# A change to a kernel

A Trainium2 kernel in raw Bass. Each change is traced through the code before it is run; then its result is given, and at the end why.

## The inputs

From the reference program:

~~~python
D_MODEL = 2048
BATCH = 1
SEQ = 128
DEPTH = 1
DEC_BATCH = 1
DEC_SEQ = 512
PAST_LEN = 128
GRID_W = 64
A_HEADS = 16
A_KV_HEADS = 4
A_GROUP = A_HEADS // A_KV_HEADS
A_HEAD_DIM = 64
A_WIDTH = A_HEADS * A_HEAD_DIM
A_KV_WIDTH = A_KV_HEADS * A_HEAD_DIM
WINDOW = 128
BLOCK = 128
ROPE_BASE = 10000.0
M_HEADS = 4
M_HEAD_DIM = 256
M_WIDTH = M_HEADS * M_HEAD_DIM
M_CHUNK = 64
EPS = 1e-6
NEG_INF = -1e30
SPLITS = (A_WIDTH, A_KV_WIDTH, A_KV_WIDTH, A_WIDTH,
          M_WIDTH, M_WIDTH, M_WIDTH, M_WIDTH, M_WIDTH, 4 * M_HEADS,
          D_MODEL, D_MODEL)
IN_WIDTH = sum(SPLITS)
kernel_name = 'hybrid_mlstm_swa_diffusion_step'
_drawn_inputs = setup_inputs
def setup_inputs(seed: int = 0) -> dict:
    key = jax.random.key(seed)
    ks = jax.random.split(key, 20)
    f32 = jnp.float32
    def nrm(k, shape, scale=1.0):
        return jax.random.normal(k, shape, f32) * scale
    H = M_HEADS
    forget_bias = jnp.linspace(3.0, 6.0, H, dtype=f32)
    zeros_h = jnp.zeros((H,), f32)
    b_gates = nrm(ks[13], (DEPTH, 4 * H), 0.01) + jnp.concatenate([zeros_h, forget_bias, zeros_h, forget_bias])[None, :]
    return {
        'x_prompt': nrm(ks[0], (BATCH, SEQ, D_MODEL)),
        'x_sample': nrm(ks[1], (DEC_BATCH, DEC_SEQ, D_MODEL)),
        'cache_k': nrm(ks[2], (DEC_BATCH, DEPTH, PAST_LEN, A_KV_HEADS, A_HEAD_DIM)),
        'cache_v': nrm(ks[3], (DEC_BATCH, DEPTH, PAST_LEN, A_KV_HEADS, A_HEAD_DIM)),
        'state_C': nrm(ks[4], (DEC_BATCH, DEPTH, 2, M_HEADS, M_HEAD_DIM, M_HEAD_DIM), 0.1),
        'state_n': nrm(ks[5], (DEC_BATCH, DEPTH, 2, M_HEADS, M_HEAD_DIM), 0.1),
        'state_m': nrm(ks[6], (DEC_BATCH, DEPTH, 2, M_HEADS)),
        'c': nrm(ks[7], (DEC_BATCH, D_MODEL)),
        'c_ctx': nrm(ks[8], (D_MODEL,)),
        'w_ada': nrm(ks[9], (DEPTH, D_MODEL, 3 * D_MODEL), 0.5 * D_MODEL ** -0.5),
        'b_ada': nrm(ks[10], (DEPTH, 3 * D_MODEL), 0.02),
        'norm_pre_w': 1.0 + nrm(ks[11], (DEPTH, D_MODEL), 0.02),
        'norm_post_w': 1.0 + nrm(ks[12], (DEPTH, D_MODEL), 0.02),
        'w_in': nrm(ks[14], (DEPTH, D_MODEL, IN_WIDTH), D_MODEL ** -0.5),
        'b_gates': b_gates,
        'mlstm_norm_w': 1.0 + nrm(ks[15], (DEPTH, M_WIDTH), 0.02),
        'attn_sink': nrm(ks[16], (DEPTH, A_HEADS), 0.5),
        'w_proj_a': nrm(ks[17], (DEPTH, M_WIDTH, D_MODEL), M_WIDTH ** -0.5),
        'w_proj_b': nrm(ks[18], (DEPTH, A_WIDTH, D_MODEL), A_WIDTH ** -0.5),
        'w_out': nrm(ks[19], (DEPTH, D_MODEL, D_MODEL), D_MODEL ** -0.5),
    }
def setup_inputs(seed=0):
    import zlib
    import numpy as np
    out = dict(_drawn_inputs(seed))
    spreads = {}
    factors = {'state_n': 4.036,
     'state_m': 2.704,
     'norm_post_w': 24.817,
     'mlstm_norm_w': 24.791,
     'attn_sink': 33.924,
     'cache_k': 5.813,
     'cache_v': 4.86}
    for name, (base, spread) in spreads.items():
        noise = np.random.default_rng([zlib.crc32(name.encode()), seed]).standard_normal(out[name].shape)
        drawn = base * np.exp(spread * noise) if base else spread * noise
        out[name] = __import__('jax').numpy.asarray(drawn.astype(out[name].dtype))
    for name, factor in factors.items():
        out[name] = (out[name] * factor).astype(out[name].dtype)
    return out
~~~

## The kernel

This version passes the check below. Parts that the changes do not touch are left out, as marked.

~~~python
from contextlib import ExitStack
import numpy as np
import concourse.bass as bass
from concourse import mybir
F32 = mybir.dt.float32
F32R = mybir.dt.float32r
ALU = mybir.AluOpType
ACT = mybir.ActivationFunctionType
AX_X = mybir.AxisListType.X
P = 128
D = 2048
KT = D // P
LAT, CTX = 512, 128
TOK = LAT + CTX
HALF_TOK = TOK // 2
NB = LAT // P
A_HEADS, KV_HEADS, HD = 16, 4, 64
M_HEADS, MD = 4, 256
EPS = 1e-6
# ... lines 20 to 22 left out
COL_M = 2560
COL_SCAN = 7680
COL_MERGE = 7696
RB_K, RB_V, RB_Z = 8, 10, 12
# ... lines 27 to 42 stand in the diff
        t[:, C_BAND + 512 * i:C_BAND + 512 * i + P] = lo
        t[:, C_BAND + 512 * i + 256:C_BAND + 512 * i + 384] = hi
    pos = np.arange(LAT)
    freq = np.float32(10000.0) ** (-np.arange(16, dtype=np.float32) / np.float32(16))
    for d in range(P):
        at = (pos // 64 if d % 64 < 32 else pos % 64).astype(np.float32)
# ... lines 49 to 52 left out
class Chain:
    def __init__(self, eng, sem):
        self.eng, self.sem, self.n, self.i, self.per = eng, sem, 0, 0, 0
    def link(self, ins):
        ins.then_inc(self.sem, 1)
        self.n += 1
        self.eng.wait_ge(self.sem, self.n + self.per * self.i)
    def enter(self, i, per):
        self.start, self.i, self.per = self.n, i, per
# ... lines 62 to 65 left out
def hybrid_layer(nc, x_prompt, x_sample, cache_k, cache_v, state_C, state_n, state_m, c, c_ctx, w_ada, b_ada,
                 norm_pre_w, norm_post_w, w_in, b_gates, mlstm_norm_w, attn_sink, w_proj_a, w_proj_b, w_out,
                 constants, y_prompt, y_sample, new_k, new_v, new_C, new_n, new_m):
    proj = nc.dram_tensor("proj_dram", (RB_ALL * P, TOK), F32, kind="Internal").ap()
    rrow = nc.dram_tensor("rrow_dram", (2 * M_HEADS, TOK), F32, kind="Internal").ap()
    gsum = nc.dram_tensor("gsum_dram", (P, 2 * D), F32, kind="Internal").ap()
    w_in_v = w_in[0].rearrange("(k p) n -> p k n", p=P)
    w_ada_v = w_ada[0].rearrange("(k p) n -> p k n", p=P)
# ... lines 74 to 76 left out
    with ExitStack() as ctx:
        def sb(name, shape, dt=F32):
            return ctx.enter_context(nc.sbuf_tensor(name, shape, dt))
        def sem(name):
            return ctx.enter_context(nc.semaphore(name))
        bank = [ctx.enter_context(nc.psum_tensor(f"bank{i}", [P, 512], F32)) for i in range(8)]
        ab = bank[4:8]
        XH = sb("XH", [P, KT, TOK], F32R)
        XL = sb("XL", [P, KT, TOK], F32R)
        Y = sb("Y", [P, KT, TOK])
        RAW = sb("RAW", [P, 4, 1024])
# ... lines 88 to 98 stand in the diff
        COLS = sb("COLS", [P, 5, 100])
        COLH = sb("COLH", [P, 5, 4])
        M0B = sb("M0B", [P, 2, M_HEADS])
        M0H = sb("M0H", [P, 2])
        MNH = sb("MNH", [P, 2])
        ENM = sb("ENM", [P, 5, 2])
        DEN = sb("DEN", [P, 2])
        ZERO = sb("ZERO", [P, 8])
        HP = sb("HP", [P, 1])
# ... lines 108 to 113 stand in the diff
            cursor[0] += n
            assert cursor[0] <= 11500, cursor[0]
            v = WORK[:, at:at + n]
            return v.rearrange(shape, **kw) if shape else v
        GI, GF, GT, GB, GM = (work(TOK) for _ in range(5))
        BIAS = work(2)
# ... lines 120 to 129 stand in the diff
        band = [AC[:, C_BAND - C_PERM + 512 * i:C_BAND - C_PERM + 512 * (i + 1)] for i in range(3)]
        cos, sin = AC[:, C_COS - C_PERM:C_SIN - C_PERM], AC[:, C_SIN - C_PERM:C_END - C_PERM]
        QT = work(2 * TOK, "p (c t) -> p c t", c=2)
        ZT = work(2 * TOK, "p (c t) -> p c t", c=2)
# ... lines 134 to 180 left out
        SSQ = work(20, "p (b n) -> p b n", b=5)
        SQS = work(512)
        OR = Y[:, :, :].rearrange("p k t -> p (k t)").rearrange("p (b n) -> p b n", b=5)
        XT = OR
        rows_in, const_in, x_in, aconst_in = sem("rows_in"), sem("const_in"), sem("x_in"), sem("aconst_in")
# ... lines 186 to 198 stand in the diff
        scan_in, scan_t, scan_e, scan_ln, scan_rows, scan_stored = (
            sem(n) for n in ("scan_in", "scan_t", "scan_e", "scan_ln", "scan_rows", "scan_stored"))
        cols_psum, cols_done = sem("cols_psum"), sem("cols_done")
        pads_zero, att_in, prep_psum, roped, kv_out, kvo_ready, ez_done = (
            sem(n) for n in ("pads_zero", "att_in", "prep_psum", "roped", "kv_out", "kvo_ready", "ez_done"))
        s_psum, neg_max, probs, probs_t, probs_t_sb, o_psum, o_ready, ot_psum, yb_done = (
            sem(n) for n in ("s_psum", "neg_max", "probs", "probs_t", "probs_t_sb", "o_psum", "o_ready", "ot_psum",
                             "yb_done"))
        ones_col, ml_in, ml_gates_in, ml_vt, ml_vt_sb, ml_s, ml_pre, ml_decay, ml_p, ml_sp, ml_pp, ml_w, ml_qs, ml_kw = (
            sem(n) for n in ("ones_col", "ml_in", "ml_gates_in", "ml_vt", "ml_vt_sb", "ml_s", "ml_pre", "ml_decay", "ml_p",
# ... lines 209 to 214 left out
        sig_done, merged = sem("sig_done"), sem("merged")
        m_hi, m_lo, gw_psum, gw_done = sem("m_hi"), sem("m_lo"), sem("gw_psum"), sem("gw_done")
        o_copied, o_sq, o_ms, o_root, o_y, stored = (
            sem(n) for n in ("o_copied", "o_sq", "o_ms", "o_root", "o_y", "stored"))
        xr_in = [sem(f"xr_in{i}") for i in range(5)]
        act_chain, dve_chain, pool_chain = sem("act_chain"), sem("dve_chain"), sem("pool_chain")
        block = ctx.enter_context(nc.Block())
        @block.sync
        def _(sp):
            sp.dma_start(CK[:, :], constants[:, 0:C_PERM]).then_inc(const_in, 16)
# ... lines 225 to 242 stand in the diff
                sp.dma_start(RAW[:, slot, :].rearrange("p (k n) -> p k n", k=k), src).then_inc(raw_in[slot], 16)
            def in_tile(t, i, col):
                for x in range(2):
# ... lines 246 to 259 stand in the diff
                sp.dma_start(AR[:, q % 2, :].rearrange("p (k n) -> p k n", k=2),
# ... lines 261 to 273 stand in the diff
            sp.wait_ge(gada_used, 32)
# ... lines 275 to 280 stand in the diff
                sp.wait_ge(kv_out, 32 * g + 16)
                rows = proj[bass.ds(HD * g + RB_K * P, HD), :]
                for e in range(2):
                    sp.dma_start(KK[HD * e:HD * e + HD, P:P + LAT], rows[:, 0:LAT]).then_inc(att_in, 16)
                sp.dma_start(QT, proj[bass.ds(256 * g, 256), :].rearrange("(c p) t -> p c t", p=P)).then_inc(att_in, 16)
                for e in range(2):
                    sp.dma_start(KK[HD * e:HD * e + HD, 768:896], rows[:, LAT:TOK]).then_inc(att_in, 16)
                    sp.dma_start(CKG[:, HD * e:HD * e + HD], cache_k[0, 0, :, g, :]).then_inc(att_in, 16)
                sp.dma_start(VVT[0:HD, :], proj[bass.ds(HD * g + RB_V * P, HD), :]).then_inc(att_in, 16)
# ... lines 290 to 293 left out
            with sp.Fori(0, 4) as g:
                for k in range(L1_TILES):
                    col = COL_MERGE + P * k + 2 * P * g if k < 2 else COL_M + P * (k - 2) + 10 * P * g
# ... lines 297 to 344 left out
            for b in range(5):
                sp.wait_ge(o_y, b + 1)
                dst = y_sample[0, b * P:(b + 1) * P, :] if b < NB else y_prompt[0]
                sp.dma_start(dst, OR[:, b, :]).then_inc(stored, 16)
# ... lines 349 to 352 left out
        def _(pool):
            chain = Chain(pool, pool_chain)
            nc.gpsimd.memset(HP[:, :], -0.5).then_inc(mnull, 1)
# ... lines 356 to 374 stand in the diff
                at = 32 * (r // 8)
                pool.dma_start(BIAS[at:at + 4, col:col + 1],
                               b_gates[0, r:r + 4].rearrange("(p o) -> p o", o=1)).then_inc(scan_in, 16)
            for r in range(2):
                pool.dma_start(M0R[32 * r:32 * r + 4, :],
                               state_m[0, 0, r].rearrange("(p o) -> p o", o=1)).then_inc(scan_in, 16)
# ... lines 381 to 394 stand in the diff
                        end = TOK - 1 if r == 0 else LAT
                        pool.dma_start(rrow[4 * r:4 * r + 4, :], GF[at:at + 4, :]).then_inc(scan_stored, 16)
                        pool.dma_start(new_m[0, 0, r].rearrange("(p o) -> p o", o=1),
# ... lines 398 to 404 stand in the diff
            chain.link(nc.gpsimd.memset(KK[:, 0:P], 0.0))
            nc.gpsimd.memset(KK[:, P + LAT:2 * P + LAT], 0.0).then_inc(pads_zero, 1)
            with pool.Fori(0, KV_HEADS) as g:
# ... lines 408 to 443 left out
            for b in range(5):
                if b == 3:
                    pool.wait_ge(lo_done, 2 * T_END)
                src = x_sample[0, b * P:(b + 1) * P, :] if b < NB else x_prompt[0]
                pool.dma_start(XRB[b], src).then_inc(xr_in[b], 16)
            pool.wait_ge(o_ms, 1)
            nc.gpsimd.tensor_tensor(RSTD[:, :], SS[:, :], HP[:, 0:1].to_broadcast([P, 5]), ALU.pow).then_inc(o_root, 1)
        @block.scalar
# ... lines 452 to 464 stand in the diff
                                               bank[2 * (t % 2) + n][:, 0:HALF_TOK], ACT.Copy)
                ins.then_inc(out_ready, 1)
            chain = Chain(act, act_chain)
            def sigmoid(out, z):
                chain.link(nc.scalar.activation(out, z, ACT.Exp, scale=-1.0))
                chain.link(nc.scalar.activation(out, out, ACT.Ln, bias=1.0))
# ... lines 471 to 499 stand in the diff
                    nc.scalar.activation(GB[0:36, :], GB[0:36, :], ACT.Ln, bias=1.0).then_inc(scan_ln, 1)
            with act.Fori(0, 4) as ch:
                for k in range(4):
# ... lines 503 to 505 left out
            with act.Fori(0, KV_HEADS) as kv:
# ... lines 507 to 516 left out
                def copy_pt(u):
# ... lines 518 to 520 left out
                    lo, cols = (P, 512) if u < 2 else (0, 512) if u < 8 else (0, P)
# ... lines 522 to 538 left out
            with act.Fori(0, M_HEADS) as h:
                chain.enter(h, 4)
                def decays():
                    act.wait_ge(ml_pre, h + 1)
                    for r in range(2):
                        for i in range(NB):
                            lo = p_at(r, i, i)
# ... lines 546 to 589 left out
            def out_squares(n, nst):
                for b in range(5):
# ... lines 592 to 594 left out
                    nc.scalar.activation(SQS, bank[b][:, :], ACT.Square,
                                         accum_out=SSQ[:, b, bass.ds(n + nst, 1)]).then_inc(o_sq, 1)
# ... lines 597 to 609 left out
        def _(dve):
            chain = Chain(dve, dve_chain)
            V = nc.vector
            def lo(i, per, gs):
                dve.wait_ge(hi_done, per * i + (gs + 1))
                V.tensor_tensor(WL[:, gs % 2, :], RAW[:, gs % 4, :], WH[:, gs % 2, :].bitcast(F32),
                                ALU.subtract).then_inc(lo_done, 1)
            dve.wait_ge(silu_e, 1)
# ... lines 618 to 663 stand in the diff
                    chain.link(V.tensor_scalar(GI[R, :], GI[R, :], BIAS[R, 0:1], None, ALU.add))
                    chain.link(V.tensor_scalar(GT[R, :], GF[R, :], BIAS[R, 1:2], None, ALU.add))
                    V.scalar_tensor_tensor(GB[R, :], GT[R, :], -1.0, GT[R, :], ALU.mult, ALU.min).then_inc(scan_t, 1)
                    dve.wait_ge(scan_ln, 1)
                    chain.link(V.scalar_tensor_tensor(GT[R, :], GT[R, :], 0.0, GB[R, :], ALU.min, ALU.subtract))
                    for r in range(2):
                        at = slice(32 * r, 32 * r + 4)
                        for c0, c1 in ((0, LAT), (LAT, TOK)):
                            cs = slice(c0, c1) if r == 0 else slice(c1 - 1, c0 - 1 if c0 else None, -1)
                            first = M0R[at, :] if c0 == 0 else 0.0
                            V.tensor_tensor_scan(GB[at, cs], GT[at, cs], GT[at, cs], 0.0, ALU.add, ALU.bypass)
                            chain.link(V.tensor_tensor_scan(GM[at, cs], GT[at, cs], GI[at, cs], first, ALU.add, ALU.max))
                    for r in range(2):
                        at = slice(32 * r, 32 * r + 4)
                        V.tensor_tensor(TA[at, :], GI[at, :], GB[at, :], ALU.subtract)
# ... lines 679 to 692 stand in the diff
                            acc = GACC[:, v, bass.ds(512 * ch, 512)]
                            at = 2 * q + k + 16 * v
                            ins = V.scalar_tensor_tensor(acc, AR[:, q % 2, 512 * k:512 * k + 512], VC[:, at:at + 1],
                                                         acc, ALU.mult, ALU.add)
                        if k == 0:
# ... lines 698 to 703 stand in the diff
                chain.enter(kv, PER_KV)
                def prepare():
                    dve.wait_ge(prep_psum, kv + 1)
# ... lines 707 to 899 left out
            def merge(i, u):
# ... lines 901 to 903 left out
                for gi in range(2):
                    for n in range(2):
                        cs = slice(n * HALF_TOK, (n + 1) * HALF_TOK)
# ... lines 907 to 921 left out
            def out_copy(n, nst):
                dve.wait_ge(w_used, 8 * n + (2 * T_OUT + 8 * nst + 8))
                for b in range(5):
                    cs = bass.ds(512 * n + 512 * nst, 512)
                    V.tensor_tensor(OR[:, b, cs], bank[b][:, :], GW[:, b // NB, cs], ALU.mult).then_inc(o_copied, 1)
            def gate_rows(j):
                dve.wait_ge(gw_psum, j + 1)
                cs = slice(512 * (j % 4), 512 * (j % 4) + 512)
# ... lines 930 to 948 left out
            for b in range(5):
                dve.wait_ge(xr_in[b], 16)
                V.scalar_tensor_tensor(OR[:, b, :], OR[:, b, :], RSTD[:, b:b + 1], XRB[b],
                                       ALU.mult, ALU.add).then_inc(o_y, 1)
        @block.tensor
        def _(pe):
            def transpose(out, in_, k=P):
                return pe.transpose(out, in_, ident[0:k, 0:k])
            pe.wait_ge(const_in, 16)
            pe.wait_ge(rows_in, 16 * 5)
# ... lines 959 to 999 stand in the diff
                for k in range(8):
                    if k_wait is not None:
                        pe.wait_ge(k_wait, k0 + k + 1)
                    for wi, (w, x) in enumerate(((wh, XH), (wh, XL), (wl, XH))):
                        for n in range(2):
                            ins = pe.matmul(banks[n][:, 0:HALF_TOK], w[:, k, :],
                                            x[:, k0 + k, n * HALF_TOK:(n + 1) * HALF_TOK],
# ... lines 1007 to 1032 stand in the diff
                def prepare():
                    pe.wait_ge(att_in, 11 * 16 * kv + 11 * 16)
                    pe.wait_ge(yb_done, 10 * kv + 1)
# ... lines 1036 to 1041 left out
                def scores(u):
# ... lines 1043 to 1049 left out
                    for e in range(2):
                        at = slice(HD * e, HD * e + HD)
# ... lines 1052 to 1218 left out
def kernel(**inputs):
# ... lines 1220 to 1223 left out
    for name in _INS:
        a = np.ascontiguousarray(inputs[name])
        arrays[f"in_{name}_dram"] = a
        args.append(nc.dram_tensor(f"in_{name}_dram", a.shape, mybir.dt.from_np(a.dtype), kind="ExternalInput").ap())
    arrays["constants_dram"] = shape_constants()
    args.append(nc.dram_tensor("constants_dram", (P, C_END), F32, kind="ExternalInput").ap())
    for i, shape in enumerate(_OUTS):
        args.append(nc.dram_tensor(f"out_{i}_dram", shape, F32, kind="ExternalOutput").ap())
# ... lines 1232 to 1234 left out
~~~

## The check

Each version is built for the chip and then run in the instruction-level simulator with its race detector on. The run must end, and the outputs must be finite and agree with the reference within bounds. A version can fail by a data race, a semaphore race, a deadlock, NaN or inf, wrong values, a read of memory that it has not written, or a refusal by the build. The simulator fills memory that was never written with NaN and refuses most reads of bytes that still belong to an earlier tile. The race detector takes semaphore waits and drains, with what follows from them, as order. Queue order serves between TensorE's matmuls and transposes, except in the row-tile case below; on another engine it does not order a compute instruction's write after an earlier compute instruction's read, whatever the distance. It also counts as data races, when nothing orders them, two engines on one PSUM bank and 32-partition quadrant, reads included; two matmuls from different row tiles of one tiling mode into one bank and quadrant; and two Pool instructions in which different Q7 cores both read or both write the same 16 partitions, the cores being counted from each operand's start partition. A wait on an engine's compute instruction covers its earlier compute instructions. Most reads of SBUF or PSUM bytes last written under another tensor's name are refused, padding included.

## Change 1, to the kernel above

~~~diff
--- before.py
+++ after.py
@@ -27,16 +27,33 @@
 RB_MQ, RB_MK, RB_MV, RB_MO, RB_MZ = 20, 28, 36, 44, 52
 RB_SCAN, RB_GA, RB_GB = 60, 61, 77
 RB_ALL = 93
-T_L0, T_L1, T_L2, T_MERGE, T_OUT, T_END = 5, 21, 69, 93, 109, 125
+T_L0, T_L1, T_L2, T_MERGE, T_OUT, T_END = 2, 18, 66, 90, 106, 122
 L1_TILES, L2_TILES = 12, 6
-ADA_USES = 16
-C_IDENT, C_TRIF, C_TRIB, C_PERM, C_BAND, C_COS, C_SIN, C_END = 0, 128, 256, 384, 512, 2048, 2560, 3072
+START_RAW, START_W = 6, 4
+START = []
+for _j in range(8):
+    START += [("ada", _j, _q) for _q in range(8)]
+    if _j >= 2:
+        START.append(("tiles", _j - 2, 0))
+START += [("tiles", 6, 0), ("tiles", 7, 0)]
+N_START = len(START)
+def start_at(kind, j, q=0):
+    return START.index((kind, j, q))
+def start_w(g):
+    return g % START_W if g < N_START - 2 else g - (N_START - 2)
+def start_w_free(g):
+    return max((p for p in range(g) if start_w(p) == start_w(g)), default=-1) + 1
+def start_raw_count(g):
+    return sum(16 if START[p][0] == "ada" else 32 for p in range(g % START_RAW, g + 1, START_RAW))
+WIDE_FREE = max(p for p in range(N_START) if start_w(p) >= 2) + 1
+C_IDENT, C_TRIF, C_TRIB, C_SEL, C_PERM, C_BAND, C_COS, C_SIN, C_END = 0, 128, 256, 384, 392, 520, 2056, 2568, 3080
 def shape_constants():
     t = np.zeros((P, C_END), np.float32)
     row, col = np.arange(P)[:, None], np.arange(P)[None, :]
     t[:, C_IDENT:C_IDENT + P] = row == col
     t[:, C_TRIF:C_TRIF + P] = np.where(row <= col, 0.0, NEG)
     t[:, C_TRIB:C_TRIB + P] = np.where(row >= col, 0.0, NEG)
+    t[0:4, C_SEL:C_SEL + 2] = np.array([[1, 0], [0, 1], [1, 0], [0, 1]], np.float32)
     t[:, C_PERM:C_PERM + P] = np.where(col % 32 < 16, -1.0 * (row == col + 16), 1.0 * (row == col - 16))
     left, right, full = np.where(col >= row, 0.0, NEG), np.where(col <= row, 0.0, NEG), np.full((P, P), NEG)
     for i, (lo, hi) in enumerate(((full, right), (left, right), (left, full))):
@@ -88,11 +105,12 @@
         WH = sb("WH", [P, 2, 1024], F32R)
         WL = sb("WL", [P, 2, 1024], F32R)
         OUTS = sb("OUTS", [P, 2, TOK])
-        CK = sb("CK", [P, 384])
+        CK = sb("CK", [P, C_PERM])
         ROWS = sb("ROWS", [88, P])
         VC = sb("VC", [P, 88])
         MODS = sb("MODS", [P, 32, 2])
         SCL = sb("SCL", [P, KT, 2])
+        CS = sb("CS", [P, KT, 4], F32R)
         ONES = sb("ONES", [P, P])
         SS = sb("SS", [P, 5])
         RSTD = sb("RSTD", [P, 5])
@@ -108,6 +126,7 @@
         WORK = sb("WORK", [P, 11500])
         ident = CK[:, 0:P]
         tri = [CK[:, P:2 * P], CK[:, 2 * P:3 * P]]
+        sel = CK[0:4, C_SEL:C_SEL + 2]
         cursor = [0]
         def work(n, shape=None, **kw):
             at = cursor[0]
@@ -120,10 +139,17 @@
         M0R = work(1)
         TA = work(TOK)
         AR = work(2048, "p (s n) -> p s n", s=2)
-        SQ = AR.rearrange("p s n -> p (s n)")
-        MR = work(1024, "p (u n) -> p u n", u=2)
+        MR = work(512)
+        SCN = work(TOK)
         cursor[0] = 11500 - 2 * D
         GACC = work(2 * D, "p (v n) -> p v n", v=2)
+        SQ = GACC[:, 0, :]
+        XTG = WORK[:, 0:4 * TOK].rearrange("p (k t) -> p k t", k=4)
+        start_raw = [RAW[:, s, :] for s in range(4)] + [AR[:, s, :] for s in range(2)]
+        wide_h = XH[:, 12:16, :].rearrange("p k t -> p (k t)")
+        wide_l = XL[:, 12:16, :].rearrange("p k t -> p (k t)")
+        start_wh = [WH[:, 0, :], WH[:, 1, :], wide_h[:, 0:1024], wide_h[:, 1024:2048]]
+        start_wl = [WL[:, 0, :], WL[:, 1, :], wide_l[:, 0:1024], wide_l[:, 1024:2048]]
         cursor[0] = 0
         AC = work(C_END - C_PERM)
         perm = AC[:, 0:P]
@@ -186,13 +212,18 @@
         m0_in, mnull = sem("m0_in"), sem("mnull")
         raw_in = [sem(f"raw_in{i}") for i in range(4)]
         gada_in = [sem(f"gada_in{i}") for i in range(2)]
-        mr_zero = sem("mr_zero")
-        silu_e, silu_done, rows_t, vc_done = sem("silu_e"), sem("silu_done"), sem("rows_t"), sem("vc_done")
-        ada_used, ada_row, ada_t, ada_out = sem("ada_used"), sem("ada_row"), sem("ada_t"), sem("ada_out")
+        start_in = [sem(f"start_in{i}") for i in range(START_RAW)]
+        start_hi, start_lo, start_used = sem("start_hi"), sem("start_lo"), sem("start_used")
+        tiles_done, tiles_out, scan_spilled = (sem(n) for n in ("tiles_done", "tiles_out", "scan_spilled"))
+        tiles_spilled = [sem(f"tiles_spilled{i}") for i in range(2)]
+        silu_e, silu_done, rows_t, vc_done, cs_done = (
+            sem(n) for n in ("silu_e", "silu_done", "rows_t", "vc_done", "cs_done"))
+        ada_row, ada_t, ada_out = sem("ada_row"), sem("ada_t"), sem("ada_out")
         gada_used, gacc_init, gacc_stored = sem("gada_used"), sem("gacc_init"), sem("gacc_stored")
         gacc_zero, gs_in, ones_set = sem("gacc_zero"), sem("gs_in"), sem("ones_set")
         sq_done, ms_done, rstd_done, xn_done = sem("sq_done"), sem("ms_done"), sem("rstd_done"), sem("xn_done")
-        scl_done, xt_psum, u_done, u_hi, u_lo = sem("scl_done"), sem("xt_psum"), sem("u_done"), sem("u_hi"), sem("u_lo")
+        scl_done, xt_psum, xt_out = sem("scl_done"), sem("xt_psum"), sem("xt_out")
+        u_done, u_hi, u_lo = sem("u_done"), sem("u_hi"), sem("u_lo")
         hi_done, lo_done, w_used = sem("hi_done"), sem("lo_done"), sem("w_used")
         out_ready = sem("out_ready")
         spilled = [sem(f"spilled{i}") for i in range(2)]
@@ -225,18 +256,27 @@
             for r0, src, n in ((0, c[0], 16), (16, c_ctx, 16), (32, norm_pre_w[0], 16), (48, b_ada[0, 0:4096], 32),
                                (80, mlstm_norm_w[0], 8)):
                 sp.dma_start(ROWS[r0:r0 + n, :], src.rearrange("(r p) -> r p", p=P)).then_inc(rows_in, 16)
-            def ada_chunk(ch):
-                for q in range(8):
-                    if not (isinstance(ch, int) and q < 4):
-                        sp.wait_ge(ada_used, 8 * ch + (q - 3))
-                    sp.dma_start(RAW[:, q % 4, :].rearrange("p (k n) -> p k n", k=2),
-                                 w_ada_v[:, 2 * q:2 * q + 2, bass.ds(512 * ch, 512)]).then_inc(raw_in[q % 4], 16)
-            ada_chunk(0)
+            def start_load(g):
+                kind, j, q = START[g]
+                s = g % START_RAW
+                if g >= START_RAW:
+                    sp.wait_ge(start_lo, g - START_RAW + 1)
+                if kind == "ada":
+                    col = 512 * (j // 2) + D * (j % 2)
+                    sp.dma_start(start_raw[s].rearrange("p (k n) -> p k n", k=2),
+                                 w_ada_v[:, 2 * q:2 * q + 2, col:col + 512]).then_inc(start_in[s], 16)
+                else:
+                    dst = start_raw[s][:, 0:768].rearrange("p (k n) -> p k n", k=2)
+                    sp.dma_start(dst[:, :, 0:256], w_in_v[:, 2 * j:2 * j + 2, 0:256]).then_inc(start_in[s], 16)
+                    sp.dma_start(dst[:, :, 256:384], w_in_v[:, 2 * j:2 * j + 2, COL_SCAN:COL_SCAN + P])\
+                        .then_inc(start_in[s], 16)
+            for g in range(4):
+                start_load(g)
             for b in range(5):
                 src = x_sample[0, b * P:(b + 1) * P, :] if b < NB else x_prompt[0]
                 sp.dma_start(XT[:, b, :], src).then_inc(x_in, 16)
-            with sp.Fori(1, 8) as ch:
-                ada_chunk(ch)
+            for g in range(4, N_START):
+                start_load(g)
             def w_half(g_base, g, slot, src, k=8):
                 if g_base is not None:
                     sp.wait_ge(lo_done, g_base)
@@ -246,14 +286,13 @@
                     g = 2 * t + x
                     slot = g % 4
                     if isinstance(i, int) and g + i < 4:
-                        sp.wait_ge(ada_used, 64 + g - 3)
+                        sp.wait_ge(start_lo, max(p for p in range(N_START) if p % START_RAW == slot) + 1)
                         lo = None
                     else:
                         lo = 2 * i + (g - 3)
                     w_half(lo, g, slot, w_in_v[:, 8 * x:8 * x + 8, bass.ds(col, P)])
-            in_tile(0, 0, COL_SCAN)
-            for t in range(1, T_L0):
-                in_tile(t, 0, P * (t - 1))
+            for t in range(T_L0):
+                in_tile(t, 0, P * (t + 2))
             def gada_half(ch, q):
                 if not (isinstance(ch, int) and q < 2):
                     sp.wait_ge(gada_used, 8 * ch + (q - 1))
@@ -261,13 +300,13 @@
                              w_ada_v[:, 2 * q:2 * q + 2, bass.ds(512 * ch + 4096, 512)]).then_inc(gada_in[q % 2], 16)
             def l0_body(ch):
                 for k in range(4):
-                    in_tile(T_L0 + k, 4 * ch, 512 * ch + P * (T_L0 - 1 + k))
+                    in_tile(T_L0 + k, 4 * ch, 512 * ch + P * (4 + k))
                     gada_half(ch, 2 * k)
                     gada_half(ch, 2 * k + 1)
-            sp.wait_ge(sq_done, 5)
+            sp.wait_ge(start_lo, N_START)
             l0_body(0)
             sp.wait_ge(scan_stored, 16 * 4)
-            sp.wait_ge(cols_done, 1)
+            sp.wait_ge(scan_rows, 1)
             sp.dma_start(AC, constants[:, C_PERM:C_END]).then_inc(aconst_in, 16)
             with sp.Fori(1, 4) as ch:
                 l0_body(ch)
@@ -275,6 +314,9 @@
             sp.dma_start(gsum, GACC.rearrange("p v n -> p (v n)")).then_inc(gacc_stored, 16)
             def attention_loads(g):
                 sp.wait_ge(gacc_stored, 16)
+                sp.wait_ge(cols_done, 1)
+                for i in range(2):
+                    sp.wait_ge(tiles_spilled[i], 16)
                 sp.wait_ge(spilled[0], 16 * ((T_L1 + 1) // 2))
                 sp.wait_ge(spilled[1], 16 * (T_L1 // 2))
                 sp.wait_ge(yb_done, 10 * g + 1)
@@ -356,19 +398,12 @@
             for n, (s, used) in enumerate(((yb_done, 1), (kv_out, 16), (ml_ya, 1), (ml_state_out, 16),
                                            (merged, 1), (o_sq, 1))):
                 nc.gpsimd.memset(ZERO[:, n:n + 1], 0.0).then_inc(s, used)
-            nc.gpsimd.memset(MR, 0.0).then_inc(mr_zero, 1)
             pool.dma_start(M0B[:, :, :].rearrange("p r h -> p (r h)"),
                            state_m[0, 0].rearrange("r h -> (r h)").partition_broadcast(P)).then_inc(m0_in, 16)
             def spill(t, i, row):
                 pool.wait_ge(out_ready, i + (t + 1))
                 pool.dma_start(proj[bass.ds(row * P, P), :], OUTS[:, t % 2, :]).then_inc(spilled[t % 2], 16)
             nc.gpsimd.memset(ONES[:, :], 1.0).then_inc(ones_set, 1)
-            nc.gpsimd.memset(GACC, 0.0).then_inc(gacc_zero, 1)
-            pool.wait_ge(gacc_zero, 1)
-            for v in range(2):
-                pool.dma_start(GACC[0:1, v, :], b_ada[0:1, 4096:6144]).then_inc(gacc_init, 16)
-            for a in (GI, GF, TA):
-                chain.link(nc.gpsimd.memset(a[0:100, :], 0.0))
             chain.link(nc.gpsimd.memset(BIAS[0:36, :], 0.0))
             chain.link(nc.gpsimd.memset(M0R[0:36, :], 0.0))
             for r, tile, col in ((0, GI, 0), (4, GF, 1), (8, GI, 0), (12, GF, 1)):
@@ -381,14 +416,26 @@
             pool.wait_ge(mnull, 1)
             pool.wait_ge(ms_done, 1)
             nc.gpsimd.tensor_tensor(RSTD[:, :], SS[:, :], HP[:, 0:1].to_broadcast([P, 5]), ALU.pow).then_inc(rstd_done, 1)
-            spill(0, 0, RB_SCAN)
-            pool.wait_ge(spilled[0], 16)
+            pool.wait_ge(sq_done, 5)
+            nc.gpsimd.memset(GACC, 0.0).then_inc(gacc_zero, 1)
+            pool.wait_ge(gacc_zero, 1)
+            for v in range(2):
+                pool.dma_start(GACC[0:1, v, :], b_ada[0:1, 4096:6144]).then_inc(gacc_init, 16)
+            pool.wait_ge(u_lo, KT)
+            for a in (GI, GF, TA):
+                chain.link(nc.gpsimd.memset(a[0:100, :], 0.0))
+            for i in range(2):
+                pool.wait_ge(tiles_out, i + 1)
+                pool.dma_start(proj[i * P:(i + 1) * P, :], OUTS[:, i, :]).then_inc(tiles_spilled[i], 16)
+            pool.wait_ge(tiles_out, 3)
+            pool.dma_start(proj[RB_SCAN * P:RB_SCAN * P + 16, :], SCN[0:16, :]).then_inc(scan_spilled, 16)
+            pool.wait_ge(scan_spilled, 16)
             for r, tile in ((0, GI), (4, GF), (8, GI), (12, GF)):
                 at = 32 * (r // 8)
                 pool.dma_start(tile[at:at + 4, :], proj[RB_SCAN * P + r:RB_SCAN * P + r + 4, :]).then_inc(scan_in, 16)
-            for t in range(1, T_L0):
-                spill(t, 0, t - 1)
-                if t == 2:
+            for t in range(T_L0):
+                spill(t, 0, t + 2)
+                if t == 0:
                     pool.wait_ge(scan_rows, 1)
                     for r in range(2):
                         at = 32 * r
@@ -398,7 +445,7 @@
                                        GM[at:at + 4, end:end + 1]).then_inc(scan_stored, 16)
             with pool.Fori(0, 4) as ch:
                 for k in range(4):
-                    spill(T_L0 + k, 4 * ch, 4 * ch + (T_L0 - 1 + k))
+                    spill(T_L0 + k, 4 * ch, 4 * ch + (4 + k))
             pool.wait_ge(gacc_stored, 16)
             pool.wait_ge(scan_stored, 16 * 4)
             pool.wait_ge(cols_done, 1)
@@ -452,13 +499,20 @@
         def _(act):
             def hi(i, per, gs):
                 slot = gs % 4
-                act.wait_ge(raw_in[slot], 4 * per * i + 16 * (ADA_USES + gs // 4 + 1))
-                if not (isinstance(i, int) and gs < 2):
+                act.wait_ge(raw_in[slot], 4 * per * i + 16 * (gs // 4 + 1))
+                if isinstance(i, int) and per * i + gs < 2:
+                    if gs == 0:
+                        act.wait_ge(start_used, N_START - 1)
+                    else:
+                        act.wait_ge(tiles_done, 3)
+                else:
                     act.wait_ge(w_used, per * i + (gs - 1))
                 nc.scalar.activation(WH[:, gs % 2, :], RAW[:, slot, :], ACT.Copy).then_inc(hi_done, 1)
             def evac(i, t):
                 act.wait_ge(w_used, 2 * i + (2 * t + 2))
-                if not (isinstance(i, int) and t + i < 2):
+                if isinstance(i, int) and t + i < 2:
+                    act.wait_ge(tiles_spilled[t], 16)
+                else:
                     act.wait_ge(spilled[t % 2], 8 * i + 16 * (t // 2))
                 for n in range(2):
                     ins = nc.scalar.activation(OUTS[:, t % 2, n * HALF_TOK:(n + 1) * HALF_TOK],
@@ -471,29 +525,66 @@
                 return nc.scalar.activation(out, out, ACT.Exp, scale=-1.0)
             act.wait_ge(rows_in, 16 * 5)
             nc.scalar.activation(OUTS[0:32, 0, 0:P], ROWS[0:32, :], ACT.Sigmoid).then_inc(silu_e, 1)
-            for b in range(5):
-                act.wait_ge(x_in, 16 * 5)
-                if b:
-                    act.wait_ge(sq_done, b)
-                nc.scalar.activation(SQ, XT[:, b, :], ACT.Square, accum_out=SS[:, b:b + 1]).then_inc(sq_done, 1)
-            act.wait_ge(scl_done, 1)
-            for k in range(KT):
-                act.wait_ge(xt_psum, k + 1)
-                if k >= 2:
-                    act.wait_ge(u_lo, k - 1)
-                nc.scalar.activation(OUTS[:, k % 2, 0:LAT], bank[2 * (k % 2)][:, :], ACT.Identity,
+            def start_hi_part(g):
+                kind, j, q = START[g]
+                s, n = g % START_RAW, 1024 if kind == "ada" else 768
+                act.wait_ge(start_in[s], start_raw_count(g))
+                if start_w_free(g):
+                    act.wait_ge(start_used, start_w_free(g))
+                nc.scalar.activation(start_wh[start_w(g)][:, 0:n], start_raw[s][:, 0:n], ACT.Copy).then_inc(start_hi, 1)
+            def transposed_x(c, f):
+                act.wait_ge(xt_psum, 5 * c + f + 1)
+                if c:
+                    act.wait_ge(u_lo, 4 * c)
+                if f < 4:
+                    ins = nc.scalar.activation(XTG[:, f, 0:LAT], bank[7][:, :], ACT.Copy)
+                else:
+                    ins = nc.scalar.activation(XTG[:, :, LAT:TOK], bank[7][:, :].rearrange("p (k t) -> p k t", k=4), ACT.Copy)
+                ins.then_inc(xt_out, 1)
+            def modulate(c, i):
+                k = 4 * c + i
+                act.wait_ge(scl_done, c + 1)
+                act.wait_ge(xt_out, 5 * c + 5)
+                nc.scalar.activation(XTG[:, i, 0:LAT], XTG[:, i, 0:LAT], ACT.Identity,
                                      bias=MODS[:, k, 0:1], scale=SCL[:, k, 0:1])
-                nc.scalar.activation(OUTS[:, k % 2, LAT:TOK], bank[2 * (k % 2) + 1][:, 0:CTX], ACT.Identity,
+                nc.scalar.activation(XTG[:, i, LAT:TOK], XTG[:, i, LAT:TOK], ACT.Identity,
                                      bias=MODS[:, k, 1:2], scale=SCL[:, k, 1:2]).then_inc(u_done, 1)
-                if k == 8:
-                    hi(0, 0, 0)
-            act.wait_ge(u_lo, KT)
+            def tiles_evac(i):
+                act.wait_ge(tiles_done, i + 1)
+                for n in range(2):
+                    cs = slice(n * HALF_TOK, (n + 1) * HALF_TOK)
+                    out, rows = (OUTS[:, i, cs], slice(0, P)) if i < 2 else (SCN[0:16, cs], slice(0, 16))
+                    ins = nc.scalar.activation(out, bank[2 * i + n][rows, 0:HALF_TOK], ACT.Copy)
+                ins.then_inc(tiles_out, 1)
+            for g in range(N_START):
+                kind, j, q = START[g]
+                if g == 4:
+                    for b in range(5):
+                        act.wait_ge(x_in, 16 * 5)
+                        if b:
+                            act.wait_ge(sq_done, b)
+                        nc.scalar.activation(SQ, XT[:, b, :], ACT.Square, accum_out=SS[:, b:b + 1]).then_inc(sq_done, 1)
+                if g == N_START - 1:
+                    for i in range(4):
+                        modulate(3, i)
+                start_hi_part(g)
+                for c in range(4):
+                    for f in range(5):
+                        if g == start_at("ada", 2 * c + 1, 2 + f) + 2:
+                            transposed_x(c, f)
+                    for i in range(4):
+                        if c < 3 and g == start_at("ada", 2 * c + 2, 4 + i):
+                            modulate(c, i)
+            hi(0, 0, 0)
+            tiles_evac(0)
+            tiles_evac(1)
             hi(0, 0, 1)
+            tiles_evac(2)
             for t in range(1, T_L0):
                 hi(0, 0, 2 * t)
                 evac(0, t - 1)
                 hi(0, 0, 2 * t + 1)
-                if t == 2:
+                if t == 1:
                     act.wait_ge(scan_t, 1)
                     nc.scalar.activation(GB[0:36, :], GB[0:36, :], ACT.Exp).then_inc(scan_e, 1)
                     act.wait_ge(scan_e, 1)
@@ -618,46 +709,73 @@
             V.tensor_tensor(ROWS[0:32, :], ROWS[0:32, :], OUTS[0:32, 0, 0:P], ALU.mult).then_inc(silu_done, 1)
             dve.wait_ge(rows_t, 1)
             V.tensor_copy(VC[:, :], bank[7][:, 0:88]).then_inc(vc_done, 1)
-            dve.wait_ge(sq_done, 5)
-            V.tensor_scalar(SS[:, :], SS[:, :], 1.0 / D, EPS, ALU.mult, ALU.add).then_inc(ms_done, 1)
-            dve.wait_ge(rstd_done, 1)
-            for b in range(5):
-                V.tensor_scalar(XT[:, b, :], XT[:, b, :], RSTD[:, b:b + 1], None, ALU.mult).then_inc(xn_done, 1)
-            def mod_row(i, u):
-                dve.wait_ge(ada_used, 16 * i + 8 * (u + 1))
-                V.tensor_copy(MR[0:2, u, :], bank[4 + u][0:2, :]).then_inc(ada_row, 1)
-            def mod_columns(i, c):
-                dve.wait_ge(ada_t, 2 * i + (c + 1))
-                V.tensor_copy(MODS[:, bass.ds(8 * i + 4 * c, 4), :],
-                              bank[6 + c % 2][:, :].rearrange("p (n v) -> p n v", v=P)[:, :, 0:2]).then_inc(ada_out, 1)
-            dve.wait_ge(mr_zero, 1)
-            mod_row(0, 0)
-            mod_row(0, 1)
-            mod_columns(0, 0)
-            with dve.Fori(1, 4) as i:
-                for u in range(2):
-                    mod_row(i, u)
-                    mod_columns(i, u - 1)
-            mod_columns(0, 7)
-            dve.wait_ge(ada_out, 8)
+            dve.wait_ge(vc_done, 1)
             for v in range(2):
-                ins = V.tensor_tensor(MODS[:, 0:32, v], MODS[:, 0:32, v], VC[:, 48:80], ALU.add)
+                ins = V.tensor_copy(CS[:, :, v], VC[:, 16 * v:16 * v + 16])
             chain.link(ins)
             for v in range(2):
-                ins = V.scalar_tensor_tensor(SCL[:, :, v], MODS[:, 16:32, v], 1.0, VC[:, 32:48], ALU.add, ALU.mult)
-            ins.then_inc(scl_done, 1)
-            for k in range(KT):
+                ins = V.tensor_tensor(CS[:, :, 2 + v], VC[:, 16 * v:16 * v + 16], CS[:, :, v].bitcast(F32), ALU.subtract)
+            ins.then_inc(cs_done, 1)
+            def start_lo_part(g):
+                n = 1024 if START[g][0] == "ada" else 768
+                dve.wait_ge(start_hi, g + 1)
+                V.tensor_tensor(start_wl[start_w(g)][:, 0:n], start_raw[g % START_RAW][:, 0:n],
+                                start_wh[start_w(g)][:, 0:n].bitcast(F32), ALU.subtract).then_inc(start_lo, 1)
+            def mod_row(j):
+                dve.wait_ge(start_used, start_at("ada", j, 7) + 1)
+                if j:
+                    dve.wait_ge(ada_t, j)
+                V.tensor_copy(MR[0:4, :], bank[6][0:4, :]).then_inc(ada_row, 1)
+            def mod_columns(j):
+                c = j // 2
+                at = 4 * c + 16 * (j % 2)
+                dve.wait_ge(ada_t, j + 1)
+                for v in range(2):
+                    ins = V.tensor_tensor(MODS[:, at:at + 4, v],
+                                          bank[7][:, 0:8].rearrange("p (n v) -> p n v", v=2)[:, :, v],
+                                          VC[:, 48 + at:52 + at], ALU.add)
+                ins.then_inc(ada_out, 1)
+                if j % 2:
+                    dve.wait_ge(ada_out, j + 1)
+                    for v in range(2):
+                        ins = V.scalar_tensor_tensor(SCL[:, 4 * c:4 * c + 4, v], MODS[:, at:at + 4, v], 1.0,
+                                                     VC[:, 32 + 4 * c:36 + 4 * c], ALU.add, ALU.mult)
+                    ins.then_inc(scl_done, 1)
+            def split_u(k):
                 dve.wait_ge(u_done, k + 1)
-                V.tensor_copy(XH[:, k, :], OUTS[:, k % 2, :]).then_inc(u_hi, 1)
+                if k >= 12:
+                    dve.wait_ge(start_used, WIDE_FREE)
+                V.tensor_copy(XH[:, k, :], XTG[:, k % 4, :]).then_inc(u_hi, 1)
                 dve.wait_ge(u_hi, k + 1)
-                V.tensor_tensor(XL[:, k, :], OUTS[:, k % 2, :], XH[:, k, :].bitcast(F32), ALU.subtract).then_inc(u_lo, 1)
-                if k == 9:
-                    lo(0, 0, 0)
+                V.tensor_tensor(XL[:, k, :], XTG[:, k % 4, :], XH[:, k, :].bitcast(F32), ALU.subtract).then_inc(u_lo, 1)
+            for g in range(N_START):
+                if g == 4:
+                    dve.wait_ge(sq_done, 5)
+                    V.tensor_scalar(SS[:, :], SS[:, :], 1.0 / D, EPS, ALU.mult, ALU.add).then_inc(ms_done, 1)
+                if g == 5:
+                    dve.wait_ge(rstd_done, 1)
+                    for b in range(5):
+                        V.tensor_scalar(XT[:, b, :], XT[:, b, :], RSTD[:, b:b + 1], None, ALU.mult).then_inc(xn_done, 1)
+                if g == N_START - 1:
+                    mod_row(7)
+                    mod_columns(7)
+                    for k in range(12, KT):
+                        split_u(k)
+                start_lo_part(g)
+                for j in range(8):
+                    if j < 7 and g == start_at("ada", j, 7) + 1:
+                        mod_row(j)
+                    if j < 7 and g == start_at("ada", j + 1, 3):
+                        mod_columns(j)
+                for k in range(12):
+                    if g == start_at("ada", 2 * (k // 4) + 2, 4 + k % 4) + 1:
+                        split_u(k)
+            lo(0, 0, 0)
             lo(0, 0, 1)
             for t in range(1, T_L0):
                 for x in range(2):
                     lo(0, 0, 2 * t + x)
-                if t == 2:
+                if t == 1:
                     R = slice(0, 36)
                     dve.wait_ge(scan_in, 16 * 10)
                     dve.wait_ge(pool_chain, 5)
@@ -679,14 +797,15 @@
                         V.tensor_scalar(TA[64 + 32 * r:68 + 32 * r, :], GM[at, :], -1.0, None, ALU.mult)
                         ins = V.tensor_tensor(GF[at, :], GB[at, :], GM[at, :], ALU.subtract)
                     ins.then_inc(scan_rows, 1)
-                if t == 4:
-                    dve.wait_ge(cols_psum, 1)
-                    V.tensor_copy(COLS[:, :, :], ab[0][:, 0:500].rearrange("p (b c) -> p b c", b=5)).then_inc(cols_done, 1)
             dve.wait_ge(gacc_init, 32)
-            with dve.Fori(0, 4) as ch:
+            def gate_chunk(ch):
                 chain.enter(ch, PER_GATE)
                 for q in range(8):
                     lo(ch, 8, 2 * T_L0 + q)
+                    if isinstance(ch, int) and q == 2:
+                        dve.wait_ge(cols_psum, 1)
+                        V.tensor_copy(COLS[:, :, :], ab[0][:, 0:500].rearrange("p (b c) -> p b c", b=5))\
+                            .then_inc(cols_done, 1)
                     dve.wait_ge(gada_in[q % 2], 64 * ch + 16 * (q // 2 + 1))
                     for k in range(2):
                         for v in range(2):
@@ -698,6 +817,10 @@
                             chain.link(ins)
                     ins.then_inc(gada_used, 1)
                     dve.wait_ge(gada_used, 8 * ch + (q + 1))
+            gate_chunk(0)
+            chain.n = chain.start
+            with dve.Fori(1, 4) as ch:
+                gate_chunk(ch)
                 chain.leave(4)
             dve.wait_ge(aconst_in, 16)
             with dve.Fori(0, KV_HEADS) as kv:
@@ -959,41 +1082,65 @@
             pe.wait_ge(silu_done, 1)
             transpose(bank[7][:, 0:88], ROWS[:, :], 88).then_inc(rows_t, 1)
             pe.wait_ge(vc_done, 1)
-            def mod_columns(i, c, first):
-                pe.wait_ge(ada_row, 2 * i + (c + 1))
-                if not first:
-                    pe.wait_ge(ada_out, 2 * i + (c - 1))
+            def mod_columns(j):
+                pe.wait_ge(ada_row, j + 1)
+                if j % 2:
+                    pe.wait_ge(xt_out, 5 * (j // 2) + 5)
+                elif j:
+                    pe.wait_ge(ada_out, j)
                 for n in range(4):
-                    ins = transpose(bank[6 + c % 2][:, n * P:(n + 1) * P], MR[:, c % 2, n * P:(n + 1) * P])
+                    ins = pe.matmul(bank[7][:, 2 * n:2 * n + 2], MR[0:4, n * P:(n + 1) * P], sel, start=True, stop=True)
                 ins.then_inc(ada_t, 1)
-            def mod_chunk(i, u, first):
-                if not first:
-                    pe.wait_ge(ada_row, 2 * i + (u - 1))
-                for q in range(8):
-                    pe.wait_ge(raw_in[q % 4], 64 * i + 16 * (2 * u + q // 4 + 1))
-                    wv = RAW[:, q % 4, :].rearrange("p (k n) -> p k n", k=2)
-                    for k in range(2):
-                        kt = 2 * q + k
-                        ins = pe.matmul(bank[4 + u][0:2, :], VC[:, kt:kt + 17:16], wv[:, k, :],
-                                        start=(kt == 0), stop=(kt == KT - 1))
-                    ins.then_inc(ada_used, 1)
-                    if q == 1 and not (first and u == 0):
-                        mod_columns(i, u - 1, first)
-            for u in range(2):
-                mod_chunk(0, u, True)
-            with pe.Fori(1, 4) as i:
-                for u in range(2):
-                    mod_chunk(i, u, False)
-            mod_columns(0, 7, False)
-            pe.wait_ge(xn_done, 5)
-            for k in range(KT):
-                if k >= 2:
-                    pe.wait_ge(u_done, k - 1)
-                for b in range(5):
-                    out = bank[2 * (k % 2)][:, b * P:(b + 1) * P] if b < NB else bank[2 * (k % 2) + 1][:, 0:P]
-                    ins = transpose(out, XT[:, b, k * P:(k + 1) * P])
+            def transposed_x(c, f):
+                if f == 0:
+                    pe.wait_ge(ada_out, 2 * c + 1)
+                else:
+                    pe.wait_ge(xt_out, 5 * c + f)
+                pe.wait_ge(xn_done, 5)
+                for i in range(4):
+                    b, k = (i, 4 * c + f) if f < 4 else (NB, 4 * c + i)
+                    ins = transpose(bank[7][:, i * P:(i + 1) * P], XT[:, b, k * P:(k + 1) * P])
                 ins.then_inc(xt_psum, 1)
-            pe.wait_ge(u_done, KT)
+            def mod_piece(g, j, q):
+                if q == 0 and j:
+                    pe.wait_ge(ada_row, j)
+                pe.wait_ge(start_lo, g + 1)
+                for k in range(2):
+                    kt = 2 * q + k
+                    for wi, w in enumerate((start_wh[start_w(g)], start_wl[start_w(g)])):
+                        ins = pe.matmul(bank[6][0:4, :], CS[:, kt, :], w[:, 512 * k:512 * k + 512],
+                                        start=(kt == 0 and wi == 0), stop=(kt == KT - 1 and wi == 1))
+                ins.then_inc(start_used, 1)
+            def start_tiles(g, m):
+                pe.wait_ge(start_lo, g + 1)
+                wh, wl = start_wh[start_w(g)], start_wl[start_w(g)]
+                for k in range(2):
+                    kt = 2 * m + k
+                    if m == 5 and k == 1:
+                        mod_columns(7)
+                    pe.wait_ge(u_lo, kt + 1)
+                    for i in range(3):
+                        cs = slice(384 * k + P * i, 384 * k + P * i + P)
+                        for wi, (w, x) in enumerate(((wh, XH), (wh, XL), (wl, XH))):
+                            for n in range(2):
+                                ins = pe.matmul(bank[2 * i + n][:, 0:HALF_TOK], w[:, cs],
+                                                x[:, kt, n * HALF_TOK:(n + 1) * HALF_TOK],
+                                                start=(kt == 0 and wi == 0), stop=(kt == KT - 1 and wi == 2))
+                        if kt == KT - 1:
+                            ins.then_inc(tiles_done, 1)
+                if kt < KT - 1:
+                    ins.then_inc(start_used, 1)
+            pe.wait_ge(cs_done, 1)
+            for g in range(N_START):
+                kind, j, q = START[g]
+                if kind == "ada":
+                    mod_piece(g, j, q)
+                    if q == 1 and j:
+                        mod_columns(j - 1)
+                    if j % 2 and 2 <= q < 7:
+                        transposed_x(j // 2, q - 2)
+                else:
+                    start_tiles(g, j)
             def product(banks, wslot, k0, kk, first, last, k_wait=None):
                 wh = WH[:, wslot, :].rearrange("p (k n) -> p k n", k=8)
                 wl = WL[:, wslot, :].rearrange("p (k n) -> p k n", k=8)
@@ -1007,26 +1154,30 @@
                                             start=(first and k == 0 and wi == 0), stop=(last and k == 7 and wi == 2))
                 return ins
             def half(i2, i, t, x, k_wait=None):
-                if x == 0 and not (isinstance(i, int) and t + i < 2):
-                    pe.wait_ge(out_ready, i + (t - 1))
+                if x == 0:
+                    if isinstance(i, int) and t + i < 2:
+                        pe.wait_ge(tiles_out, i + t + 1)
+                    else:
+                        pe.wait_ge(out_ready, i + (t - 1))
                 pe.wait_ge(lo_done, i2 + (2 * t + x + 1))
                 ins = product(bank[2 * (t % 2):2 * (t % 2) + 2], x, 8 * x, 8, x == 0, x == 1, k_wait)
                 ins.then_inc(w_used, 1)
-            for x in range(2):
-                half(0, 0, 0, x, u_lo)
-            for t in range(1, T_L0):
+            for t in range(T_L0):
                 for x in range(2):
-                    if t == 4 and x == 0:
-                        pe.wait_ge(scan_rows, 1)
-                        for b in range(5):
-                            ins = transpose(ab[0][:, 100 * b:100 * b + 100], TA[0:100, b * P:(b + 1) * P], 100)
-                        ins.then_inc(cols_psum, 1)
                     half(0, 0, t, x)
-            pe.wait_ge(cols_done, 1)
-            with pe.Fori(0, 4) as ch:
+            def l0_chunk(ch):
                 for k in range(4):
                     for x in range(2):
+                        if isinstance(ch, int) and k == 1 and x == 0:
+                            pe.wait_ge(scan_rows, 1)
+                            for b in range(5):
+                                ins = transpose(ab[0][:, 100 * b:100 * b + 100], TA[0:100, b * P:(b + 1) * P], 100)
+                            ins.then_inc(cols_psum, 1)
                         half(8 * ch, 4 * ch, T_L0 + k, x)
+            l0_chunk(0)
+            with pe.Fori(1, 4) as ch:
+                l0_chunk(ch)
+            pe.wait_ge(cols_done, 1)
             pe.wait_ge(aconst_in, 16)
             pe.wait_ge(pads_zero, 1)
             with pe.Fori(0, KV_HEADS) as kv:
~~~

### Trace

1. The hunks in order.
- Constants: T_L0 5→2, later stage starts shift by 3, START schedule helpers, C_SEL added and C_PERM 392.
- CK is [P, C_PERM]; CS [P,KT,4] F32R and `sel` are new.
- WORK: MR 512, SCN 640, SQ in GACC, XTG over WORK[0:2560], wide W slots in XH/XL[12:16].
- Semaphores: start_*, tiles_*, scan_spilled, cs_done and xt_out added.
- SP: `start_load` over 6 raw slots, two L0 lead tiles, attention waits on cols_done and tiles_spilled.
- Pool: GACC and GI/GF/TA memsets moved, spills of tiles and SCN.
- ACT: hi and evac first-use waits, start loop, transposed x, modulate, tiles_evac.
- DVE: CS split, start lows, mod rows and columns, split_u, gate chunk 0 peeled.
- PE: ada as F32R on bank 6, columns and x transposes on bank 7, three tiles on banks 0..5, L0 chunk 0 peeled.

2. Schedule numbers. Ada j=0 is g 0..7, j=1 8..15, j=2 16..23, tiles0 24, tiles1 33, tiles2 42, tiles3 51, tiles4 60, ada 7 61..68, tiles5 69, tiles6 70, tiles7 71. N_START is 72. W slots are g%4, with 70→0 and 71→1. `start_w_free(70)`=69 and `start_w_free(71)`=70 match the last users 68 and 69. WIDE_FREE=68 (g=67, slot 3). Stage starts 2, 2+16=18, +48=66, +24=90, +16=106, +16=122 agree.

3. WORK space. GI..GM end at 3200, BIAS 3202, M0R 3203, TA 3843, AR 5891, MR 6403, SCN 7043, and GACC starts at 7404, so nothing meets. XTG covers GI, GF, GT, GB. Does the Pool memset of GI race with XTG? `pool.wait_ge(u_lo, KT)` closes it. SQ in GACC is closed by `pool.wait_ge(sq_done, 5)`.

4. Wide slots. `split_u(12)` overwrites XH[12] after `start_used` 68, when g=67's matmuls are done. Tiles0..5 read only kt≤11, so they never read a W slot as x. Closed.

5. Raw slots. Load g waits for start_lo g-5, and a tile piece adds 32, matching `start_raw_count`. For in_tile, slot 0's last start use is g=66 and the wait is 67; slot 3 waits 70. The gada loads into AR come after `sp.wait_ge(start_lo, N_START)`. Closed.

6. Deadlock in the start, first round: PE at g=10 `transposed_x(0,0)` waits ada_out 1. DVE gives it at g=11 after low 11. ACT hi(11) needs start_used 8, already met. ACT evacuates f=0 at g=12 (start_used 9), and PE's f=1 at g=11 then gets xt_out 1. Middle: modulate(0,i) at g=20..23 needs scl_done 1, from DVE at g=19. Tiles0 at 24 needs u_lo 2, from g=21,22. Tiles2 at 42 needs u_lo 6, from g=39,40.
Last: PE in tiles5 reaches `mod_columns(7)` needing ada_row 8. DVE issues it at g=71 before low 71, needing start_used 69, met. xt_out 20 comes from ACT g=69. ACT g=71 modulates after scl_done 4, then hi(71) needs start_used 70, met after tiles5. No cycle.

7. PSUM and values in the start. Bank 6 holds one group per j; the next waits ada_row j. Bank 7 alternates: even columns wait ada_out j, odd columns wait xt_out, and transposes wait ada_out 2c+1 or the prior xt_out. `start=True` in bank 7 belongs to single-shot outputs, and clears bits only. MR rows are hi0, hi1, lo0, lo1; sel rows [1,0],[0,1],[1,0],[0,1] sum rows 0+2 and 1+3. sel arrives with `constants[:, 0:C_PERM]`, awaited by `const_in`. Banks 0..5 accumulate from kt 0 to 15 with one start each. Values hold.

8. Handover of W slots. start_used totals 71, since m=7 does not increment. hi(0,0,0) waits 71, covering slot 0's last use (g=70). hi(0,0,1) waits tiles_done 3, covering g=71. PE half t=0 waits tiles_out 1 and t=1 waits 2 for banks 0..3. Closed.

9. Scan and columns. pool_chain is still 5 (BIAS, M0R, GI, GF, TA); scan_in is still 10 DMAs. AC overwrites WORK[0:2688], up to part of GM, after scan_stored 64 and scan_rows; TA starts at 3203, so the later PE transpose is safe. PE transposes TA at k=1 with w_used 6 posted. DVE at q=2 needs hi of gs=6, which waits w_used 5. No cycle. Gate chain: `chain.n = chain.start` before Fori(1,4) gives start+n+per*ch, matching the peeled trip.

10. OUTS at the handover. tiles_evac(0) and (1) write OUTS[:,0] and OUTS[:,1]. Pool issues `pool.dma_start(proj[i * P:(i + 1) * P, :], OUTS[:, i, :])` with tiles_spilled[i]. Who waits before each slot is rewritten? The evac branch is `if isinstance(i, int) and t + i < 2: act.wait_ge(tiles_spilled[t], 16)`. With T_L0=2 the Python loop `for t in range(1, T_L0)` runs only t=1, so it calls only `evac(0, 0)`. Slot 0 is covered.
Tile 1 is evacuated afterwards, inside the unchanged `with act.Fori(0, 4) as ch:`. Its three body lines (503 to 505) are left out. But `evac(0, t - 1)` lags by one, the Python loop stops at tile 0, and out_ready must reach 2 for PE's tile 3, so tile 1's evacuation must be there, with index T_L0-1=1 and offset 4*ch.
There `i` is a register expression, so the else branch applies: `act.wait_ge(spilled[t % 2], 8 * i + 16 * (t // 2))` = spilled[1] ≥ 0 on trip 0. It is met at once.

11. Can another path order the DMA read of OUTS[:,1] before ACT's write? ACT earlier waits scan_t, which follows scan_in 160. Pool issued the last four of those DMAs after `pool.wait_ge(scan_spilled, 16)`. That wait concerns the SCN DMA, issued after the OUTS[:,1] DMA on the same queue. The Trainium skill's DMA page says completion is not FIFO per issuing engine, and only a DMA's own full count shows it landed. tiles_spilled[1] is waited on by name only in SP's attention_loads, long after. `w_used` 4 comes from PE, which waited tiles_out, not the spill. So nothing orders ACT's second write to OUTS[:,1] after the DMA's read. At the old T_L0=5 the same Fori position carried tile 4 and waited spilled[0] ≥ 32, a real wait.

12. Remaining places. The later SP waits `16*((T_L1+1)//2)` and `16*(T_L1//2)` give 9 tiles per slot for 18, right. attention_loads also waits tiles_spilled for proj rows 0..255. The left-out later stages cannot be checked for tile parity; the printed helpers use t generally.

13. Weighing. The start schedule, its wide slots and bank 7 close. The open access is the first Fori evacuation on ACT writing OUTS slot 1 against Pool's spill DMA of tiles row block 1. The tiles_spilled[1] branch meant for it is unreachable from a symbolic index. The one reservation is that lines 503 to 505 are not printed. Forecast: the race detector reports a data race on OUTS.

Verdict before the run: it fails with a data race (chance of passing: 14 in 100).

### Result

The version passed the check. It also gave the right result on a Trainium2 chip.

## Why change 1 passed

A near version failed with a semaphore race:

~~~text
SemaphoreRace: Activation (I-1791) waits for semaphore $123 tiles_spilled >= 16, which can be met by Pool (I-1023) (incremented it to 16) and also by Pool (I-1025) (incremented it to 32): on hardware the wait may pass after either.
~~~

From that version to this one:

~~~diff
--- before.py
+++ after.py
@@ -215,6 +215,6 @@
         start_in = [sem(f"start_in{i}") for i in range(START_RAW)]
         start_hi, start_lo, start_used = sem("start_hi"), sem("start_lo"), sem("start_used")
-        tiles_done, tiles_out, tiles_spilled, scan_spilled = (
-            sem(n) for n in ("tiles_done", "tiles_out", "tiles_spilled", "scan_spilled"))
+        tiles_done, tiles_out, scan_spilled = (sem(n) for n in ("tiles_done", "tiles_out", "scan_spilled"))
+        tiles_spilled = [sem(f"tiles_spilled{i}") for i in range(2)]
         silu_e, silu_done, rows_t, vc_done, cs_done = (
             sem(n) for n in ("silu_e", "silu_done", "rows_t", "vc_done", "cs_done"))
@@ -316,5 +316,6 @@
                 sp.wait_ge(gacc_stored, 16)
                 sp.wait_ge(cols_done, 1)
-                sp.wait_ge(tiles_spilled, 16 * 2)
+                for i in range(2):
+                    sp.wait_ge(tiles_spilled[i], 16)
                 sp.wait_ge(spilled[0], 16 * ((T_L1 + 1) // 2))
                 sp.wait_ge(spilled[1], 16 * (T_L1 // 2))
@@ -426,5 +427,5 @@
             for i in range(2):
                 pool.wait_ge(tiles_out, i + 1)
-                pool.dma_start(proj[i * P:(i + 1) * P, :], OUTS[:, i, :]).then_inc(tiles_spilled, 16)
+                pool.dma_start(proj[i * P:(i + 1) * P, :], OUTS[:, i, :]).then_inc(tiles_spilled[i], 16)
             pool.wait_ge(tiles_out, 3)
             pool.dma_start(proj[RB_SCAN * P:RB_SCAN * P + 16, :], SCN[0:16, :]).then_inc(scan_spilled, 16)
@@ -511,5 +512,5 @@
                 act.wait_ge(w_used, 2 * i + (2 * t + 2))
                 if isinstance(i, int) and t + i < 2:
-                    act.wait_ge(tiles_spilled, 16 * (t + 1))
+                    act.wait_ge(tiles_spilled[t], 16)
                 else:
                     act.wait_ge(spilled[t % 2], 8 * i + 16 * (t // 2))
~~~

The tightest place is OUTS at the handover. `evac(0, 0)` rewrites slot 0 while Pool's spill of `OUTS[:, 0, :]` may still be reading it. It runs before ACT's `scan_t` wait, so only `act.wait_ge(tiles_spilled[t], 16)` protects it.

In the near version both spills raised one `tiles_spilled`, and this wait was `16 * (t + 1)`, 16 for t=0. The message says so: a wait >= 16 that I-1023 or I-1025 can meet. The rule is in the message and in the Trainium skill's DMA page: completions of two DMAs in flight on one semaphore can fill the count before the first has landed. One semaphore per slot removes it.

Slot 1 meets no effective named wait, since `spilled[1]` is asked for 0. A longer path likely orders it. Pool issues that spill, then the SCN spill, waits `scan_spilled` 16, and only then issues the last `scan_in` DMAs. DVE waits `scan_in` 160 and raises `scan_t`; ACT waits for that before the Fori. By the DMA page, a SWDGE transfer posts from all 16 engines, on one queue, and within each engine's ring an earlier descriptor has finished reading when a later one completes. The full 16 therefore implies that OUTS slot 1 has been read. That the checker follows exactly this path is inferred from the pass.

The trace in hindsight. The forecast was wrong. Step 11 failed. It found the path through `pool.wait_ge(scan_spilled, 16)` and `act.wait_ge(scan_t, 1)`, then dropped it because completion is "not FIFO per issuing engine". That sentence is about HWDGE, where a later DMA may use fewer engines. These spills are issued from Pool, and the same page says SWDGE posts from all 16 engines. The hazard is also a write after a DMA's read, and the page does guarantee an earlier descriptor's read once a later one on the same ring completes. Both points, with the printed order of the spills, would have closed the suspicion.

Step 10 was right that the slot 1 evacuation bypasses `tiles_spilled[1]`, but step 13 took a bypassed wait for a missing order. Step 10 closed slot 0 as "covered" without asking why each slot has its own semaphore. The suspected fault on slot 1 is in the passing version as a bypassed wait, not as a reported race.

To carry over. When a peeled or shortened loop turns a named wait on a Pool DMA's read into a zero wait, follow later full-count waits on the same SWDGE queue before calling a race. Give two DMAs in flight separate semaphores if a wait counts only one of them and the other's increment is ordered neither after that wait nor after the increment it counted.
